# Tail of the final RMSNorm: last row and its mean square handled in two column halves, output rows reshared between Vector and Pool

A Trainium2 kernel in raw Bass, reviewed for correctness before it was run.

## The reference

~~~python
import math
import jax, jax.numpy as jnp
from jax import lax
import numpy as np
D_MODEL = 1024
BATCH = 1
SEQ = 512
DEPTH = 2
N_MEM = 256
A_HEADS = 8
A_HEAD_DIM = 64
A_WIDTH = A_HEADS * A_HEAD_DIM
KV_RANK = 128
IDX_HEADS = 8
IDX_DIM = 32
TOPK_MAX = 256
Q_BLOCK = 128
POOL_WINDOWS = (2, 4, 8, 16)
N_POOL_GROUPS = 4
POOL_GROUP = 64
POOL_WIDTH = N_POOL_GROUPS * POOL_GROUP
C_HEADS = 4
C_HEAD_DIM = 64
C_WIDTH = C_HEADS * C_HEAD_DIM
N_BRANCH = 3
REL_BUCKETS = 32
REL_MAX_DIST = 128
D_FF = 2816
EPS = 1e-6
NEG = -1e30
IN_SPLITS = (A_WIDTH, KV_RANK, IDX_HEADS * IDX_DIM, IDX_DIM, IDX_HEADS,
             POOL_WIDTH, C_WIDTH, N_BRANCH * D_MODEL)
IN_WIDTH = sum(IN_SPLITS)
kernel_name = "hybrid_dsa_pool_memattn_macaron"
def _split_points(sizes):
    pts, acc = [], 0
    for s in sizes[:-1]:
        acc += s
        pts.append(acc)
    return pts
def rmsnorm(x, g):
    xf = x.astype(jnp.float32)
    y = xf * lax.rsqrt(jnp.mean(xf * xf, axis=-1, keepdims=True) + EPS)
    return (y * g.astype(jnp.float32)).astype(x.dtype)
def swiglu(x, w_in, w_out):
    a, b = jnp.split(x @ w_in, 2, axis=-1)
    return (jax.nn.silu(a) * b) @ w_out
def t5_bucket(dist):
    max_exact = REL_BUCKETS // 2
    n = jnp.maximum(dist, 0)
    nf = jnp.maximum(n, 1).astype(jnp.float32)
    large = max_exact + (jnp.log(nf / max_exact) / math.log(REL_MAX_DIST / max_exact)
                         * (REL_BUCKETS - max_exact)).astype(jnp.int32)
    large = jnp.minimum(large, REL_BUCKETS - 1)
    return jnp.where(n < max_exact, n, large)
def dsa_attention(q, c_kv, iq, ik, iw, w_uk, w_uv, rel_bias):
    B, S = q.shape[0], q.shape[1]
    k_sel = min(TOPK_MAX, S // 4)
    n_blk = S // Q_BLOCK
    q_lat = jnp.einsum('bshd,rhd->bshr', q, w_uk)
    key_pos = jnp.arange(S)
    scale = A_HEAD_DIM ** -0.5
    idx_scale = IDX_DIM ** -0.5
    w_scale = IDX_HEADS ** -0.5
    def block(i):
        start = i * Q_BLOCK
        qp = start + jnp.arange(Q_BLOCK)
        iq_b = lax.dynamic_slice_in_dim(iq, start, Q_BLOCK, axis=1)
        iw_b = lax.dynamic_slice_in_dim(iw, start, Q_BLOCK, axis=1)
        ql_b = lax.dynamic_slice_in_dim(q_lat, start, Q_BLOCK, axis=1)
        dots = jax.nn.relu(jnp.einsum('bqhd,bkd->bqhk', iq_b, ik) * idx_scale)
        score = jnp.einsum('bqh,bqhk->bqk', iw_b * w_scale, dots).astype(jnp.float32)
        causal = key_pos[None, :] <= qp[:, None]
        score = jnp.where(causal[None], score, -jnp.inf)
        _, idx = lax.top_k(score, k_sel)
        valid = idx <= qp[None, :, None]
        c_sel = jax.vmap(lambda c, j: c[j])(c_kv, idx)
        logits = jnp.einsum('bqhr,bqkr->bqhk', ql_b, c_sel).astype(jnp.float32) * scale
        bias = rel_bias[t5_bucket(qp[None, :, None] - idx)]
        logits = logits + jnp.transpose(bias, (0, 1, 3, 2)).astype(jnp.float32)
        logits = jnp.where(valid[:, :, None, :], logits, NEG)
        p = jax.nn.softmax(logits, axis=-1).astype(c_sel.dtype)
        o_lat = jnp.einsum('bqhk,bqkr->bqhr', p, c_sel)
        return jnp.einsum('bqhr,rhd->bqhd', o_lat, w_uv)
    out = lax.map(block, jnp.arange(n_blk))
    return jnp.moveaxis(out, 0, 1).reshape(B, S, A_WIDTH)
def pool_mixer(z, w_pool, pool_scale):
    B, S, C = z.shape
    zf = z.astype(jnp.float32)
    cs = jnp.cumsum(zf, axis=1)
    wmax = max(POOL_WINDOWS)
    cs_pad = jnp.pad(cs, ((0, 0), (wmax, 0), (0, 0)))
    pos = jnp.arange(1, S + 1, dtype=jnp.float32)
    outs = []
    for g, w in enumerate(POOL_WINDOWS):
        lo, hi = g * POOL_GROUP, (g + 1) * POOL_GROUP
        win_sum = cs[:, :, lo:hi] - cs_pad[:, wmax - w: wmax - w + S, lo:hi]
        count = jnp.minimum(pos, float(w))[None, :, None]
        pooled = win_sum / count - zf[:, :, lo:hi]
        outs.append(jnp.einsum('bsc,cd->bsd', pooled.astype(z.dtype), w_pool[g]))
    return jnp.concatenate(outs, axis=-1) * pool_scale
def mem_attention(qc, mem_n, w_mem_kv):
    B, S = qc.shape[0], qc.shape[1]
    M = mem_n.shape[1]
    k, v = jnp.split(mem_n @ w_mem_kv, 2, axis=-1)
    q = qc.reshape(B, S, C_HEADS, C_HEAD_DIM)
    k = k.reshape(B, M, C_HEADS, C_HEAD_DIM)
    v = v.reshape(B, M, C_HEADS, C_HEAD_DIM)
    logits = jnp.einsum('bshd,bmhd->bhsm', q, k).astype(jnp.float32) * C_HEAD_DIM ** -0.5
    p = jax.nn.softmax(logits, axis=-1).astype(v.dtype)
    return jnp.einsum('bhsm,bmhd->bshd', p, v).reshape(B, S, C_WIDTH)
def setup_inputs(seed: int = 0) -> dict:
    key = jax.random.key(seed)
    ks = jax.random.split(key, 24)
    f32 = jnp.float32
    L = DEPTH
    def nrm(k, shape, fan_in):
        return jax.random.normal(k, shape, f32) * fan_in ** -0.5
    def gain(k, shape):
        return 1.0 + 0.05 * jax.random.normal(k, shape, f32)
    return {
        "x": jax.random.normal(ks[0], (BATCH, SEQ, D_MODEL), f32),
        "mem": jax.random.normal(ks[1], (BATCH, N_MEM, D_MODEL), f32),
        "rel_bias": 0.5 * jax.random.normal(ks[2], (REL_BUCKETS, A_HEADS), f32),
        "ffn1_norm": gain(ks[3], (L, D_MODEL)),
        "ffn1_w_in": nrm(ks[4], (L, D_MODEL, 2 * D_FF), D_MODEL),
        "ffn1_w_out": nrm(ks[5], (L, D_FF, D_MODEL), D_FF),
        "mix_norm": gain(ks[6], (L, D_MODEL)),
        "w_in": nrm(ks[7], (L, D_MODEL, IN_WIDTH), D_MODEL),
        "kv_norm": gain(ks[8], (L, KV_RANK)),
        "w_uk": nrm(ks[9], (L, KV_RANK, A_HEADS, A_HEAD_DIM), KV_RANK),
        "w_uv": nrm(ks[10], (L, KV_RANK, A_HEADS, A_HEAD_DIM), KV_RANK),
        "w_pool": nrm(ks[11], (L, N_POOL_GROUPS, POOL_GROUP, POOL_GROUP), POOL_GROUP),
        "pool_scale": gain(ks[12], (L, POOL_WIDTH)),
        "mem_norm": gain(ks[13], (L, D_MODEL)),
        "w_mem_kv": nrm(ks[14], (L, D_MODEL, 2 * C_WIDTH), D_MODEL),
        "w_branch_a": nrm(ks[15], (L, A_WIDTH, D_MODEL), A_WIDTH),
        "w_branch_b": nrm(ks[16], (L, POOL_WIDTH, D_MODEL), POOL_WIDTH),
        "w_branch_c": nrm(ks[17], (L, C_WIDTH, D_MODEL), C_WIDTH),
        "w_out": nrm(ks[18], (L, D_MODEL, D_MODEL), D_MODEL),
        "ffn2_norm": gain(ks[19], (L, D_MODEL)),
        "ffn2_w_in": nrm(ks[20], (L, D_MODEL, 2 * D_FF), D_MODEL),
        "ffn2_w_out": nrm(ks[21], (L, D_FF, D_MODEL), D_FF),
        "final_norm": gain(ks[22], (D_MODEL,)),
    }
def reference(x, mem, rel_bias, ffn1_norm, ffn1_w_in, ffn1_w_out, mix_norm, w_in, kv_norm,
              w_uk, w_uv, w_pool, pool_scale, mem_norm, w_mem_kv, w_branch_a, w_branch_b,
              w_branch_c, w_out, ffn2_norm, ffn2_w_in, ffn2_w_out, final_norm):
    B, S, D = x.shape
    split_pts = _split_points(IN_SPLITS)
    h = x
    for l in range(DEPTH):
        h = h + 0.5 * swiglu(rmsnorm(h, ffn1_norm[l]), ffn1_w_in[l], ffn1_w_out[l])
        u = rmsnorm(h, mix_norm[l])
        q_a, c_kv, iq, ik, iw, z_pool, q_c, gate_pre = jnp.split(u @ w_in[l], split_pts, axis=-1)
        q_a = q_a.reshape(B, S, A_HEADS, A_HEAD_DIM)
        c_kv = rmsnorm(c_kv, kv_norm[l])
        iq = iq.reshape(B, S, IDX_HEADS, IDX_DIM)
        y_a = dsa_attention(q_a, c_kv, iq, ik, iw, w_uk[l], w_uv[l], rel_bias)
        y_b = pool_mixer(z_pool, w_pool[l], pool_scale[l])
        y_c = mem_attention(q_c, rmsnorm(mem, mem_norm[l]), w_mem_kv[l])
        g = jax.nn.sigmoid(gate_pre).reshape(B, S, N_BRANCH, D)
        merged = (g[:, :, 0] * (y_a @ w_branch_a[l])
                  + g[:, :, 1] * (y_b @ w_branch_b[l])
                  + g[:, :, 2] * (y_c @ w_branch_c[l]))
        h = h + merged @ w_out[l]
        h = h + 0.5 * swiglu(rmsnorm(h, ffn2_norm[l]), ffn2_w_in[l], ffn2_w_out[l])
    return rmsnorm(h, final_norm)
_drawn_inputs = setup_inputs
def setup_inputs(seed=0):
    import zlib
    import numpy as np
    out = dict(_drawn_inputs(seed))
    spreads = {}
    factors = {'kv_norm': 4.947, 'mem_norm': 8.0}
    for name, (base, spread) in spreads.items():
        noise = np.random.default_rng([zlib.crc32(name.encode()), seed]).standard_normal(out[name].shape)
        drawn = base * np.exp(spread * noise) if base else spread * noise
        out[name] = __import__('jax').numpy.asarray(drawn.astype(out[name].dtype))
    for name, factor in factors.items():
        out[name] = (out[name] * factor).astype(out[name].dtype)
    return out
~~~

## The kernel before

This version passed the check below.

Parts that the change does not touch are left out, as marked.

~~~python
import math
from contextlib import ExitStack
import numpy as np
import concourse.bass as bass
from concourse import mybir
F32 = mybir.dt.float32
F32R = mybir.dt.float32r
ALU = mybir.AluOpType
ACT = mybir.ActivationFunctionType
AX = mybir.AxisListType
P = 128
D = 1024
T = 512
L = 2
M = 256
KD = D // P
QB = T // P
H = 8
HD = 64
R = 128
IH = 8
ID = 32
CH = 4
TOPK = 128
FF = 2816
FC = FF // P
BUCKETS = 32
MAXDIST = 128
EPS = 1e-6
NEG = -1e30
ABOVE_ALL = 3e38
PICKED = -3e38
WINDOWS = (2, 4, 8, 16)
WMAX = max(WINDOWS)
RAW_SLOTS, SPLIT_SLOTS, BANKS = 2, 4, 4
HALF = (12, 10)
U_FFN = 2 * sum(HALF) + 2 * 16
C_FFN = 2 * sum(HALF) + 2 * 8
U_MEM, C_MEM = U_FFN, C_FFN
U_IN, C_IN = U_MEM + 4, C_MEM + 4
N_IN = 20
U_GBC, C_GBC = U_IN + N_IN, C_IN + N_IN
U_BA, C_BA = U_GBC + 3 * KD, C_GBC + 4 * KD
U_WO, C_WO = U_BA + KD, C_BA + KD
U_FFN2, C_FFN2 = U_WO + KD, C_WO + KD
UNITS, CHUNKS = U_FFN2 + U_FFN, C_FFN2 + C_FFN
assert UNITS % SPLIT_SLOTS == 0 and CHUNKS % BANKS == 0
G_MIX, G_FFN2, G_NEXT, G_MEM, G_KV, G_POOL = 0, 8, 16, 24, 32, 33
W_POOL, W_UK, W_UV, N_PAR = 35, 163, 675, 1187
K_ID, K_ONE, K_CAUSAL, K_COUNT, K_GAIN, N_CONST = 0, 128, 256, 384, 416, 424
N_SCORES = 3 * IH
NBIAS = 384
X_BESIDE_UNITS = 5
N_WARM = 7
FIRST_PIECES = 4
LAST_BY_VECTOR = (4, 5, 6, 7, 2, 3)
LAST_BY_POOL = (0, 1)
def attention_steps():
    s = [("C", qb, hp) for qb in range(QB) for hp in range(2)] + [("Q", 0, 0)]
    late = None
    for qb in range(QB):
        a = [("A", qb, h) for h in range(H)]
        if late:
            a.insert(3, late)
        if qb + 1 < QB:
            a += [("N", 0, 0)] * int(qb > 0) + [("Q", qb + 1, 0)]
        if qb == 0:
            a += [("B", 0, 0), ("B", 1, 0)]
        late = ("U", qb, 0)
        s += a
    return s + [("N", 0, 0)] * 3 + [late]
STEPS = attention_steps()
SOFTMAX = [i for i, s in enumerate(STEPS) if s[0] in "AC"]
N_SOFT = len(SOFTMAX)
KIND_INDEX = [sum(1 for t in STEPS[:i] if t[0] == s[0]) for i, s in enumerate(STEPS)]
FIRST_STEPS, FIRST_TWO = 6, 14
AFTER = 8
SCORES_BESIDE = {5: (3, 5, 7), 6: (0, 7), 7: (1, 3, 5, 7), 8: (7,), 9: (1, 3, 5, 7), 10: (7,),
                 11: (1, 3, 5, 7), 12: (7,), 13: (1, 3, 5, 7)}
STEPLESS = (0,)
MEANS_AT = {("in", slot): piece for piece, slot in enumerate((11, 13, 14, 15, 16))}
# ... lines 82 to 122 left out
SLOTS, PLAN = slot_plan()
# ... lines 124 to 136 left out
S_USES = s_uses()
S_INDEX = {u: n for n, u in enumerate(S_USES)}
# ... lines 139 to 165 left out
def trunk(nc, xT, memT, wA, wB0, wB1, wM, wR, par, const, hot, out, bias_once, bias_rows):
    ctx = ExitStack()
    with ctx:
        def sb(name, shape, dt=F32, scope=ctx):
            return scope.enter_context(nc.sbuf_tensor(name, shape, dt))
        def sem(name):
            return ctx.enter_context(nc.semaphore(name))
# ... lines 173 to 255 left out
        pt = sg
        misc = ta
        iwT = probs[0:8, 1, :]
        ckv_sq = probs[:, 0, :]
        ckv_rms = probs[:, 2, :]
        ident = cst[:, K_ID:K_ID + P]
        ones = cst[:, K_ONE:K_ONE + P]
        causal = cst[:, K_CAUSAL:K_CAUSAL + P]
        bias_scratch = near_bias[:, :, :].rearrange("p a t -> p (a t)")
        hot_rel = bias_scratch[0:BUCKETS, 0:NBIAS + H]
        hot_sb = bias_scratch[0:BUCKETS, 0:NBIAS]
        rel_sb = bias_scratch[0:BUCKETS, NBIAS:NBIAS + H]
        bias_table = bias_scratch[0:H, 4 * P:4 * P + NBIAS]
        def masks(qb):
            return causal if qb == 0 else picks[qb][:, :]
        def gain(at, k):
            return pr[:, bass.ds(at + k, 1)]
        bank = [ctx.enter_context(nc.psum_tensor(f"bank{i}", [P, 512], F32)) for i in range(BANKS)]
        sbank = [ctx.enter_context(nc.psum_tensor(f"sbank{i}", [P, 512], F32)) for i in range(2)]
        tbank = ctx.enter_context(nc.psum_tensor("tbank", [P, 512], F32))
        obank = ctx.enter_context(nc.psum_tensor("obank", [P, 512], F32))
        const_loaded = sem("const_loaded")
        gain_loaded = sem("gain_loaded")
        warm_ready = sem("warm_ready")
        first_piece = sem("first_piece")
        piece_high = sem("piece_high")
        rel_loaded = sem("rel_loaded")
        x_loaded = [sem(f"x_loaded{k}") for k in range(KD)]
        mem_loaded = sem("mem_loaded")
        par_loaded = sem("par_loaded")
        raw_landed = [sem(f"raw_landed{s}") for s in range(RAW_SLOTS)]
        rounded = sem("rounded")
        split_done = sem("split_done")
        unit_used = sem("unit_used")
        evacuated = sem("evacuated")
        sigmoid_ready = sem("sigmoid_ready")
        scaled = sem("scaled")
        gated = sem("gated")
        hidden_high = sem("hidden_high")
        h_added = sem("h_added")
        u_high = sem("u_high")
        squared = sem("squared")
        u_ready = sem("u_ready")
# ... lines 299 to 354 left out
        scalar_step = sem("scalar_step")
        def unit_at(l, u):
            return l * UNITS + (u + 1 + SPLIT_SLOTS)
        def chunk_at(l, c):
# ... lines 359 to 364 left out
        class Steps:
            def __init__(self, eng, s):
                self.eng, self.s, self.n = eng, s, 0
            def done(self, ins):
                self.n += 1
                ins.then_inc(self.s, 1)
# ... lines 371 to 379 left out
        def _(sp):
# ... lines 381 to 393 left out
            def layer(l):
                def units(src, per_layer, first, count, cols, unit, skip=0):
                    with sp.Fori(skip, count // RAW_SLOTS) as j:
                        for s in range(RAW_SLOTS):
# ... lines 398 to 431 left out
            for n, k in enumerate(LAST_BY_VECTOR):
                sp.wait_ge(out_ready, n + 1)
                sp.dma_start(out[:, k, :], gate_a[:, k, :]).then_inc(out_stored[k], 16)
            for k in LAST_BY_VECTOR:
                sp.wait_ge(out_stored[k], 16)
        @block.gpsimd
        def _(pool):
            for _s in range(RAW_SLOTS):
                pool.sem_inc(split_done, 1)
            def split(l, group, unit, w, cols):
                slot = w % RAW_SLOTS
                pool.wait_ge(raw_landed[slot], (l * (UNITS // RAW_SLOTS) + group) * 16 + 16)
                apart(pool, (unit_used, unit + 1))
                pool.tensor_scalar(wH[:, w, 0:cols], raw[:, slot, 0:cols], 1.0, 0.0, ALU.mult, ALU.add
                                   ).then_inc(rounded, 1)
                pool.wait_ge(rounded, unit + 1)
                pool.tensor_tensor(wL[:, w, 0:cols], raw[:, slot, 0:cols], wH[:, w, 0:cols].bitcast(F32),
                                   ALU.subtract).then_inc(split_done, 1)
            def split_pieces(l, s):
                slot, w = s % RAW_SLOTS, s
                unit = l * UNITS + s
                pool.wait_ge(raw_landed[slot], (l * (UNITS // RAW_SLOTS) + s // RAW_SLOTS) * 16 + 16)
                apart(pool, (unit_used, unit + 1))
                for piece, cols in enumerate((slice(0, 4 * P), slice(4 * P, 8 * P))):
                    high = pool.tensor_scalar(wH[:, w, cols], raw[:, slot, cols], 1.0, 0.0, ALU.mult, ALU.add)
                    high.then_inc(piece_high, 1)
                    pool.wait_ge(piece_high, l * (2 * FIRST_PIECES) + (2 * s + piece + 1))
                    low = pool.tensor_tensor(wL[:, w, cols], raw[:, slot, cols], wH[:, w, cols].bitcast(F32),
                                             ALU.subtract)
                    low.then_inc(first_piece if piece == 0 else split_done, 1)
                pool.sem_inc(rounded, 1)
            with pool.Fori(0, L) as l:
                def units(first, count, cols, skip=0):
                    with pool.Fori(skip, count // SPLIT_SLOTS) as j:
                        for s in range(SPLIT_SLOTS):
                            split(l, j * (SPLIT_SLOTS // RAW_SLOTS) + (first + s) // RAW_SLOTS,
                                  l * UNITS + j * SPLIT_SLOTS + (first + s), s, cols)
                def ffn_units(first):
                    if first == 0:
                        for s in range(FIRST_PIECES):
                            split_pieces(l, s)
                    units(first, 24, 1024, skip=int(first == 0))
                    units(first + 24, 16, 768)
                    units(first + 40, 20, 1024)
                    units(first + 60, 16, 640)
                ffn_units(0)
                units(U_MEM, 24, 1024)
                with pool.Fori(0, 2) as j:
                    for i in range(12):
                        split(l, j * (12 // RAW_SLOTS) + (U_GBC + i) // RAW_SLOTS, l * UNITS + j * 12 + (U_GBC + i),
                              (U_GBC + i) % SPLIT_SLOTS, 1024 if i % 3 < 2 else 512)
                units(U_BA, KD, 512)
                units(U_WO, KD, 1024)
                ffn_units(U_FFN2)
            pool.wait_ge(norm_taken, L * 5 + 2)
            for k in LAST_BY_POOL:
                pool.tensor_tensor(gate_a[:, k, :], h[:, k, :], rms[:, :], ALU.mult).then_inc(out_ready_pool, 1)
        @block.tensor
        def _(pe):
            for _s in range(SPLIT_SLOTS):
                pe.sem_inc(unit_used, 1)
            pe.sem_inc(norm_taken, 1)
            def take_unit(unit):
                pe.wait_ge(split_done, unit + 1 + RAW_SLOTS)
            def free_bank(chunk):
                pe.wait_ge(evacuated, chunk + 1)
            def exact(dst, w, tiles, hi, lo, first=True, last=True, before=None, within=None):
                for i, (t, k) in enumerate(tiles):
                    if before:
                        before(k)
                    a, b = wH[:, w, t * P:(t + 1) * P], wL[:, w, t * P:(t + 1) * P]
                    pe.matmul(dst, a, hi[:, k, :], start=first and i == 0, stop=False)
                    pe.matmul(dst, b, hi[:, k, :], start=False, stop=False)
                    mm = pe.matmul(dst, a, lo[:, k, :], start=False, stop=last and i == len(tiles) - 1)
                    if within and i in within:
                        within[i]()
                return mm
            def mean_square(weights, src, n, cols=T):
                pe.wait_ge(norm_taken, n)
                pe.matmul(obank[:, 0:cols], weights, src[:, 0:cols], start=True, stop=True).then_inc(norm_mean, 1)
            def rows_later(dst, w, ready, high, low):
                for k in range(KD):
# ... lines 514 to 525 left out
            pe.wait_ge(rel_loaded, 16)
            pe.matmul(tbank[0:H, 0:NBIAS], rel_sb, hot_sb, start=True, stop=True).then_inc(bias_full, 1)
            for l in range(L):
                def ffn(unit, chunk, u_from, ssq_count, norm_n):
                    def hidden(j, u, c, first):
                        for i in range(4):
# ... lines 532 to 539 left out
                            if first and i == 0:
                                rows_later(bank[i][:, :], i, weights,
                                           lambda k: pe.wait_ge(u_high, l * 24 + (u_from + k + 1)),
                                           lambda k: pe.wait_ge(u_ready, l * 24 + (u_from + k + 1))
                                           ).then_inc(unit_used, 1)
                                continue
                            exact(bank[i][:, :], i, [(k, k) for k in range(KD)], u0H, u0L,
                                  before=weights).then_inc(unit_used, 1)
                            if first and i == 1:
                                pe.wait_ge(weights_set, 3)
                                pe.wait_ge(ssq_added, l * 24 + ssq_count)
                                mean_square(over_d[:, :], ssq, l * 5 + norm_n)
                    def outs(u, c, n_hid, hid_chunk):
                        half = n_hid // 2
                        with pe.Fori(0, 2) as j:
                            for i in range(4):
                                free_bank(l * CHUNKS + j * 4 + (c + i))
                                for part_ in range(2):
# ... lines 558 to 563 left out
                                    exact(bank[i][:, :], (2 * i + part_) % SPLIT_SLOTS, tiles, hidH, hidL, first=part_ == 0,
                                          last=part_ == 1, before=ready).then_inc(unit_used, 1)
                    hidden(0, unit, chunk, True)
                    with pe.Fori(1, HALF[0] // 2) as j:
# ... lines 568 to 747 left out
                for at in SLOTS:
                    kind, i = at
                    if kind == "in":
# ... lines 751 to 758 left out
                        exact(bank[(C_IN + cof) % BANKS][:, :], (U_IN + off) % SPLIT_SLOTS,
                              [(k, k) for k in range(KD)], u1H, u1L, before=ready,
                              within=small_steps(PLAN[at])).then_inc(unit_used, 1)
                    else:
                        take_unit(l * UNITS + (U_GBC + 3 * i + 2))
# ... lines 764 to 769 left out
                        exact(bank[c % BANKS][:, :], w, [(0, 4), (1, 5)], yH, yL)
                        exact(bank[(c + 1) % BANKS][:, :], w, [(2, 6), (3, 7)], yH, yL).then_inc(unit_used, 1)
                    if at == ("in", 2):
                        apart(pe, (ik_ready, l * 3 + 3))
# ... lines 774 to 786 left out
                        if tile == AFTER:
                            step(n)
                for f in range(KD):
                    take_unit(l * UNITS + (U_BA + f))
                    free_bank(l * CHUNKS + (C_BA + f))
                    if f == 0:
                        pe.wait_ge(ya_ready, l * 4 + 4)
                    exact(bank[(C_BA + f) % BANKS][:, :], (U_BA + f) % SPLIT_SLOTS, [(k, k) for k in range(4)],
                          yaH, yaL).then_inc(unit_used, 1)
                for f in range(KD):
                    take_unit(l * UNITS + (U_WO + f))
                    free_bank(l * CHUNKS + (C_WO + f))
                    ready = None
                    if f == 0:
                        def ready(k):
                            pe.wait_ge(evacuated, chunk_at(l, C_BA + k))
                    exact(bank[(C_WO + f) % BANKS][:, :], (U_WO + f) % SPLIT_SLOTS, [(k, k) for k in range(KD)],
                          u1H, u1L, before=ready).then_inc(unit_used, 1)
                ffn(U_FFN2, C_FFN2, 16, 24, 5)
            pe.wait_ge(norm_taken, L * 5 + 1)
            pe.wait_ge(ssq_added, L * 24 + 7)
            pe.matmul(obank[:, :], over_d[:, :], ssq[:, :], start=True, stop=False)
            pe.wait_ge(squared, L * 24 + 8)
            pe.matmul(obank[:, :], over_d[:, :], ta[:, :], start=False, stop=True).then_inc(norm_mean, 1)
        @block.scalar
        def _(act):
            own = Steps(act, scalar_step)
            def root(n, dst, cols=T):
                act.preload_act_table_set("natural_log_exp_and_others")
                act.wait_ge(weights_set, 3)
                act.wait_ge(norm_mean, n)
                own.done(act.activation(dst, obank[:, 0:cols], ACT.Ln, bias=eps[:, 0:1]))
                own.wait()
                act.activation(dst, dst, ACT.Exp, scale=-0.5).then_inc(norm_root, 1)
            for k in range(X_BESIDE_UNITS):
                act.dma_start(h[:, k, :], xT[:, k, :]).then_inc(x_loaded[k], 16)
            act.preload_act_table_set("sigmoid_and_others")
            act.wait_ge(gain_loaded, 16)
            def first_square(k):
                if k >= 2:
                    act.wait_ge(ssq_added, k - 1)
                act.activation(sbank[k % 2][:, :], h[:, k, :], ACT.Square).then_inc(squared, 1)
            for k in range(KD):
                act.wait_ge(x_loaded[k], 16)
                act.activation(u0H[:, k, :], h[:, k, :], ACT.Copy,
                               scale=cst[:, K_GAIN + k:K_GAIN + k + 1]).then_inc(u_high, 1)
                if k < 4:
                    first_square(k)
            for k in range(4, KD):
                first_square(k)
            act.wait_ge(bias_full, 1)
            act.activation(bias_table, tbank[0:H, 0:NBIAS], ACT.Copy).then_inc(bias_copied, 1)
            act.wait_ge(bias_copied, 1)
            act.dma_start(bias_once, bias_table).then_inc(bias_stored, 16)
# ... lines 841 to 844 left out
            for l in range(L):
                def ffn(chunk, hid_from, root_n, hi, g, n_from):
# ... lines 847 to 857 left out
                    if chunk == 0:
# ... lines 859 to 863 left out
                        for k in range(KD):
                            if k >= 2:
                                act.wait_ge(mem_ssq, l * KD + (k - 1))
                            act.activation(sbank[k % 2][:, 0:M], mem[:, k, :], ACT.Square).then_inc(mem_squared, 1)
                        root(l * 5 + 2, mem_rms[:, :], M)
                        act.preload_act_table_set("sigmoid_and_others")
                    with act.Fori(0, HALF[1] // 2) as j:
                        hidden(j, hid_from + HALF[0])
                def last_half(chunk, n_from, g, hi):
                    with act.Fori(0, 2) as j:
                        for i in range(4):
                            n = l * 24 + j * 4 + (n_from + i + 1)
                            apart(act, (h_added, n - KD))
                            act.activation(hi[:, bass.ds(j * 4 + i, 1), :].rearrange("p a t -> p (a t)"),
                                           bank[i][:, :], ACT.Copy, scale=gain(g, j * 4 + i)).then_inc(u_high, 1)
                            apart(act, (evacuated, chunk_at(l, chunk + 52 + i) + j * 4), (ssq_added, n - 2))
                            act.activation(sbank[i % 2][:, :], h[:, bass.ds(j * 4 + i, 1), :].rearrange("p a t -> p (a t)"),
                                           ACT.Square).then_inc(squared, 1)
                ffn(0, 0, 1, u1H, G_MIX, 8)
                act.wait_ge(mem_normed, l + 1)
                for k in range(KD):
                    act.activation(mem_hi[:, k, :], mem[:, k, :], ACT.Copy,
                                   scale=pr[:, G_MEM + k:G_MEM + k + 1]).then_inc(mem_high, 1)
                last_half(0, 8, G_MIX, u1H)
                root(l * 5 + 3, rms[:, :])
# ... lines 889 to 944 left out
                def take_values(i):
# ... lines 946 to 953 left out
                    elif b % 4 == 3:
                        act.wait_ge(v_full, l * N_SOFT + (m + 1))
                        act.activation(olat[b // 4], obank[:, :], ACT.Copy).then_inc(olat_ready, 1)
                def gate(at):
                    c = N_IN + 4 * ((at - N_IN) // 2) + (at - N_IN) % 2
                    g = gate_bc[:, at % 2, :]
                    act.wait_ge(evacuated, chunk_at(l, C_IN + c))
                    own.done(act.activation(g, g, ACT.Exp, scale=-1.0))
                    own.wait()
                    own.done(act.activation(g, g, ACT.Ln, bias=cst[:, K_ONE:K_ONE + 1]))
                    own.wait()
                    act.activation(g, g, ACT.Exp, scale=-1.0).then_inc(gate_exp, 1)
                def step(i, gate_at=None):
                    if i >= 3 and i - 3 in SOFTMAX:
                        for v in both(i - 3, 1):
# ... lines 969 to 977 left out
                def score(s):
# ... lines 979 to 981 left out
                    act.activation(sbank[n % 2][:, 0:width], sbank[n % 2][:, 0:width], ACT.Relu,
                                   scale=ID ** -0.5).then_inc(relu_ready, 1)
                for at in SLOTS:
                    kind, i = at
# ... lines 986 to 994 left out
                    if at == ("in", 1):
                        act.wait_ge(evacuated, chunk_at(l, C_IN + 1))
                        act.activation(ckv_sq, ckv[:, :], ACT.Square).then_inc(ckv_squared, 1)
                    if at == ("in", 2):
                        root(l * 5 + 4, ckv_rms)
# ... lines 1000 to 1015 left out
                        step(n, gate_at)
                    if gate_at is not None and not end:
                        gate(gate_at)
                for f in range(KD):
                    act.activation(gate_a[:, f, :], gate_a[:, f, :], ACT.Sigmoid).then_inc(gate_ready, 1)
                for f in range(KD):
                    act.wait_ge(merged_sum, l * KD + (f + 1))
                    act.activation(u1H[:, f, :], bank[(C_BA + f) % BANKS][:, :], ACT.Copy).then_inc(merged_high, 1)
                for k in range(KD):
                    src = bank[(C_WO + k) % BANKS][:, :]
                    act.wait_ge(h_added, l * 24 + (8 + k + 1))
                    act.activation(u0H[:, k, :], src, ACT.Copy,
                                   scale=pr[:, G_FFN2 + k:G_FFN2 + k + 1]).then_inc(u_high, 1)
                    act.wait_ge(evacuated, chunk_at(l, C_WO + k))
                    act.wait_ge(ssq_added, l * 24 + (16 + k - 1))
                    act.activation(sbank[k % 2][:, :], h[:, k, :], ACT.Square).then_inc(squared, 1)
                ffn(C_FFN2, sum(HALF), 5, u0H, G_NEXT, 24)
                if l < L - 1:
                    last_half(C_FFN2, 24, G_NEXT, u0H)
                else:
                    act.preload_act_table_set("natural_log_exp_and_others")
                    for k in range(KD):
                        act.wait_ge(h_added, l * 24 + (16 + k + 1))
                        if k >= 2 and k < KD - 1:
                            act.wait_ge(ssq_added, l * 24 + (24 + k - 1))
                        act.activation(sbank[k % 2][:, :] if k < KD - 1 else ta[:, :], bank[k % BANKS][:, :],
                                       ACT.Square).then_inc(squared, 1)
                        if k < 4:
                            act.activation(h[:, k, :], bank[k % BANKS][:, :], ACT.Copy,
                                           scale=gain(G_NEXT, k)).then_inc(evacuated, 1)
                own.restart()
            root(L * 5 + 1, rms[:, :])
            for n, k in enumerate(LAST_BY_POOL):
                act.wait_ge(out_ready_pool, n + 1)
                act.dma_start(out[:, k, :], gate_a[:, k, :]).then_inc(out_stored[k], 16)
            for k in LAST_BY_POOL:
                act.wait_ge(out_stored[k], 16)
        @block.vector
        def _(dve):
            own = Steps(dve, vector_step)
            for _b in range(BANKS):
                dve.sem_inc(evacuated, 1)
            def inverse_rms(n, dst, cols=T):
                mean = obank[:, 0:cols]
                dve.wait_ge(norm_root, n)
                own.done(dve.scalar_tensor_tensor(mean, mean, EPS, dst, ALU.add, ALU.mult))
                own.wait()
                own.done(dve.scalar_tensor_tensor(mean, mean, -0.5, dst, ALU.mult, ALU.mult))
                own.wait()
                own.done(dve.scalar_tensor_tensor(dst, mean, 1.5, dst, ALU.add, ALU.mult))
                own.wait()
                dve.sem_inc(norm_taken, 1)
            dve.memset(over_d[:, :], 1.0 / D).then_inc(weights_set, 1)
            dve.memset(over_r[:, :], 1.0 / R).then_inc(weights_set, 1)
            dve.memset(eps[:, :], EPS).then_inc(weights_set, 1)
            dve.memset(ta[:, :], 0.0).then_inc(warm_ready, 1)
            own.done(dve.memset(ssq[:, :], 0.0))
            own.wait()
            dve.wait_ge(gain_loaded, 16)
            def first_low(k):
                dve.wait_ge(x_loaded[k], 16)
                dve.wait_ge(u_high, k + 1)
                dve.scalar_tensor_tensor(u0L[:, k, :], h[:, k, :], cst[:, K_GAIN + k:K_GAIN + k + 1],
                                         u0H[:, k, :].bitcast(F32), ALU.mult, ALU.subtract).then_inc(u_ready, 1)
            def first_sum(k):
                dve.wait_ge(squared, k + 1)
                if k:
                    dve.wait_ge(ssq_added, k)
                dve.tensor_tensor(ssq[:, :], sbank[k % 2][:, :], ssq[:, :], ALU.add).then_inc(ssq_added, 1)
            for k in range(KD):
                first_low(k)
# ... lines 1087 to 1092 left out
            for l in range(L):
                def ffn(unit, chunk, hid_from, norm_n):
                    def hidden(j, u, c, hid):
                        for i in range(2):
                            n = l * 44 + j * 2 + (hid + i + 1)
                            a, b = bank[2 * i][:, :], bank[2 * i + 1][:, :]
                            dve.wait_ge(unit_used, unit_at(l, u + 2 * i) + j * 4)
                            dve.tensor_tensor(a, a, rms[:, :], ALU.mult).then_inc(scaled, 1)
                            dve.wait_ge(unit_used, unit_at(l, u + 2 * i + 1) + j * 4)
                            own.done(dve.tensor_tensor(b, b, rms[:, :], ALU.mult))
                            dve.wait_ge(sigmoid_ready, n)
                            dve.tensor_tensor(ta[:, :], a, sg[:, 0, :], ALU.mult).then_inc(evacuated, 1)
                            own.wait()
                            dve.wait_ge(evacuated, chunk_at(l, c + 2 * i) + j * 4)
                            dve.tensor_tensor(b, b, ta[:, :], ALU.mult).then_inc(gated, 1)
                            dve.wait_ge(hidden_high, n)
                            kk = bass.ds(j * 2 + i, 1)
# ... lines 1110 to 1117 left out
                    if unit == 0:
                        own.done(dve.memset(ssq[:, 0:M], 0.0))
                        own.wait()
                        for k in range(KD):
                            dve.wait_ge(mem_squared, l * KD + (k + 1))
# ... lines 1123 to 1126 left out
                    with dve.Fori(0, 2) as j:
                        for i in range(4):
                            dve.wait_ge(unit_used, unit_at(l, unit + 24 + 2 * i + 1) + j * 8)
                            row = h[:, bass.ds(j * 4 + i, 1), :].rearrange("p a t -> p (a t)")
                            dve.scalar_tensor_tensor(row, bank[i][:, :], 0.5, row, ALU.mult, ALU.add
# ... lines 1132 to 1138 left out
                    own.done(dve.memset(ssq[:, :], 0.0))
                def finish_h(k, ps, sq, scale, n, g, hi, lo):
                    row = (lambda t: t[:, k, :]) if isinstance(k, int) else (
                        lambda t: t[:, bass.ds(k, 1), :].rearrange("p a t -> p (a t)"))
                    dve.scalar_tensor_tensor(ps, ps, scale, row(h), ALU.mult, ALU.add).then_inc(h_added, 1)
                    dve.wait_ge(h_added, n - KD)
                    dve.wait_ge(u_high, n)
                    dve.scalar_tensor_tensor(row(lo), ps, gain(g, k), row(hi).bitcast(F32),
                                             ALU.mult, ALU.subtract).then_inc(u_ready, 1)
                    dve.tensor_copy(row(h), ps).then_inc(evacuated, 1)
                    dve.wait_ge(squared, n)
                    dve.wait_ge(ssq_added, n - 1)
                    dve.tensor_tensor(ssq[:, :], sq, ssq[:, :], ALU.add).then_inc(ssq_added, 1)
                def last_half(unit, n_from, g, hi, lo):
                    own.restart()
# ... lines 1154 to 1317 left out
                for at in SLOTS:
# ... lines 1319 to 1324 left out
                    if kind == "in":
                        off = i if i < N_IN else N_IN + 3 * ((i - N_IN) // 2) + (i - N_IN) % 2
                        cof = i if i < N_IN else N_IN + 4 * ((i - N_IN) // 2) + (i - N_IN) % 2
                        src = bank[(C_IN + cof) % BANKS][:, :]
                        dve.wait_ge(unit_used, unit_at(l, U_IN + off))
                        if i == 0:
                            dve.tensor_tensor(misc[0:40, :], src[0:40, :], rms[0:40, :], ALU.mult
# ... lines 1332 to 1335 left out
                        else:
                            dst = (ckv[:, :] if i == 1 else iq[:, i - 2, :] if i < 4 else q[:, i - 6, :] if i < 10
                                   else z[:, i - 10, :] if i < 12 else gate_a[:, i - 12, :] if i < N_IN
                                   else gate_bc[:, i % 2, :])
                            dve.tensor_tensor(dst, src, rms[:, :], ALU.mult).then_inc(evacuated, 1)
                    else:
                        dve.wait_ge(unit_used, unit_at(l, U_GBC + 3 * i + 2))
                        c = C_GBC + 4 * i + 2
                        dve.wait_ge(gate_exp, l * 16 + (2 * i + 2))
# ... lines 1345 to 1347 left out
                        own.done(dve.tensor_tensor(last, last, gate_bc[:, 1, :], ALU.mult))
                        own.wait()
                        dve.wait_ge(evacuated, chunk_at(l, c))
                        dve.tensor_tensor(part[:, i, :], last, ta[:, :], ALU.add).then_inc(evacuated, 1)
                    if at == ("in", 2):
                        dve.wait_ge(ik_ready, l * 3 + 3)
# ... lines 1354 to 1356 left out
                        dve.tensor_scalar(iw[:, :, :].rearrange("p a b -> p (a b)"), tbank[:, 0:QB * IH],
                                          IH ** -0.5, None, ALU.mult).then_inc(iw_ready, 1)
                        dve.wait_ge(iw_ready, l + 1)
                    if at in (("in", 2), ("in", 3)):
# ... lines 1361 to 1379 left out
                for f in range(KD):
                    merged = bank[(C_BA + f) % BANKS][:, :]
                    dve.wait_ge(unit_used, unit_at(l, U_BA + f))
                    dve.wait_ge(gate_ready, l * KD + (f + 1))
                    own.done(dve.tensor_tensor(merged, merged, gate_a[:, f, :], ALU.mult))
                    if f:
                        merged_low(f - 1)
                    own.wait()
                    if f == 0:
                        dve.wait_ge(evacuated, chunk_at(l, C_BA - 1))
                    dve.tensor_tensor(merged, merged, part[:, f, :], ALU.add).then_inc(merged_sum, 1)
                merged_low(KD - 1)
                own.done(dve.memset(ssq[:, :], 0.0))
                own.restart()
                for k in range(KD):
                    dve.wait_ge(unit_used, unit_at(l, U_WO + k))
                    finish_h(k, bank[(C_WO + k) % BANKS][:, :], sbank[k % 2][:, :], 1.0,
                             l * 24 + (16 + k + 1), G_FFN2, u0H, u0L)
                ffn(U_FFN2, C_FFN2, sum(HALF), 5)
                if l < L - 1:
                    last_half(U_FFN2, 24, G_NEXT, u0H, u0L)
            own.restart()
            for k in range(KD):
                total = bank[k % BANKS][:, :]
                dve.wait_ge(unit_used, unit_at(L - 1, U_FFN2 + 60 + 2 * k + 1))
                dve.scalar_tensor_tensor(total, total, 0.5, h[:, k, :], ALU.mult, ALU.add).then_inc(h_added, 1)
                if k < KD - 1:
                    dve.wait_ge(squared, L * 24 + (k + 1))
                    dve.wait_ge(ssq_added, L * 24 + k)
                    dve.tensor_tensor(ssq[:, :], sbank[k % 2][:, :], ssq[:, :], ALU.add).then_inc(ssq_added, 1)
            inverse_rms(L * 5 + 1, rms[:, :])
            for k in LAST_BY_VECTOR:
                if k >= 4:
                    dve.scalar_tensor_tensor(gate_a[:, k, :], bank[k % BANKS][:, :], gain(G_NEXT, k), rms[:, :],
                                             ALU.mult, ALU.mult).then_inc(out_ready, 1)
                else:
                    dve.tensor_tensor(gate_a[:, k, :], h[:, k, :], rms[:, :], ALU.mult).then_inc(out_ready, 1)
def tiles(w):
    k, n = w.shape
    return w.reshape(k // P, P, n // P, P).transpose(2, 1, 0, 3)
def lay_out(i):
    a = {n: np.asarray(v) for n, v in i.items()}
    cat, flat = np.concatenate, lambda t: t.reshape(t.shape[0], P, -1)
    wA, wB0, wB1, wM, wR, par = [], [], [], [], [], []
    per_part = lambda g: g.reshape(-1, P).T
    for l in range(L):
        for f in ("ffn1", "ffn2"):
            t = flat(tiles(a[f + "_w_in"][l]))
            wA.append(t.reshape(2, FC, P, -1).transpose(1, 0, 2, 3).reshape(2 * FC, P, -1))
            t = tiles(a[f + "_w_out"][l])
            for dst, x, y in ((wB0, 0, HALF[0]), (wB1, HALF[0], FC)):
                half = t[:, :, x:y].reshape(KD, P, 2, -1).transpose(0, 2, 1, 3)
                dst.append(half.reshape(2 * KD, P, -1))
        w = a["w_in"][l]
# ... lines 1434 to 1458 left out
def kernel(**inputs):
# ... lines 1460 to 1463 left out
    args = [nc.dram_tensor(n, v.shape, F32, kind="ExternalInput").ap() for n, v in arrays.items()]
    out = nc.dram_tensor("outT", (P, KD, T), F32, kind="ExternalOutput").ap()
    bias_once = nc.dram_tensor("bias_once", (H, NBIAS), F32, kind="Internal").ap()
    bias_rows = nc.dram_tensor("bias_rows", (H, P, NBIAS), F32, kind="Internal").ap()
# ... lines 1468 to 1471 left out
~~~

## The change

The change shortens the serial chain at the end of the kernel. The last 128-feature row of the final residual is formed in two column halves. Square, mean, root and Newton refinement then run as a two-stage pipeline over PE, ACT and DVE, with a separate PSUM bank for each half's mean. The root reuses the activation table already preloaded. One more output row moves from the Vector engine to Pool.

~~~diff
--- before.py
+++ after.py
@@ -52,10 +52,11 @@
 NBIAS = 384
 X_BESIDE_UNITS = 5
 N_WARM = 7
 FIRST_PIECES = 4
-LAST_BY_VECTOR = (4, 5, 6, 7, 2, 3)
-LAST_BY_POOL = (0, 1)
+LAST_BY_VECTOR = (4, 5, 6, 7, 3)
+LAST_BY_POOL = (0, 1, 2)
+COLUMN_HALVES = (slice(0, T // 2), slice(T // 2, T))
 def attention_steps():
     s = [("C", qb, hp) for qb in range(QB) for hp in range(2)] + [("Q", 0, 0)]
     late = None
     for qb in range(QB):
@@ -273,8 +274,10 @@
         bank = [ctx.enter_context(nc.psum_tensor(f"bank{i}", [P, 512], F32)) for i in range(BANKS)]
         sbank = [ctx.enter_context(nc.psum_tensor(f"sbank{i}", [P, 512], F32)) for i in range(2)]
         tbank = ctx.enter_context(nc.psum_tensor("tbank", [P, 512], F32))
         obank = ctx.enter_context(nc.psum_tensor("obank", [P, 512], F32))
+        last_means = [obank[:, 0:T // 2], tbank[:, 0:T // 2]]
+        last_row = [sbank[1 - c][:, COLUMN_HALVES[c]] for c in range(2)]
         const_loaded = sem("const_loaded")
         gain_loaded = sem("gain_loaded")
         warm_ready = sem("warm_ready")
         first_piece = sem("first_piece")
@@ -482,9 +485,9 @@
                               (U_GBC + i) % SPLIT_SLOTS, 1024 if i % 3 < 2 else 512)
                 units(U_BA, KD, 512)
                 units(U_WO, KD, 1024)
                 ffn_units(U_FFN2)
-            pool.wait_ge(norm_taken, L * 5 + 2)
+            pool.wait_ge(norm_taken, L * 5 + 3)
             for k in LAST_BY_POOL:
                 pool.tensor_tensor(gate_a[:, k, :], h[:, k, :], rms[:, :], ALU.mult).then_inc(out_ready_pool, 1)
         @block.tensor
         def _(pe):
@@ -804,11 +807,14 @@
                           u1H, u1L, before=ready).then_inc(unit_used, 1)
                 ffn(U_FFN2, C_FFN2, 16, 24, 5)
             pe.wait_ge(norm_taken, L * 5 + 1)
             pe.wait_ge(ssq_added, L * 24 + 7)
-            pe.matmul(obank[:, :], over_d[:, :], ssq[:, :], start=True, stop=False)
-            pe.wait_ge(squared, L * 24 + 8)
-            pe.matmul(obank[:, :], over_d[:, :], ta[:, :], start=False, stop=True).then_inc(norm_mean, 1)
+            for c in range(2):
+                pe.matmul(last_means[c], over_d[:, :], ssq[:, COLUMN_HALVES[c]], start=True, stop=False)
+            for c in range(2):
+                pe.wait_ge(squared, L * 24 + 8 + c)
+                pe.matmul(last_means[c], over_d[:, :], ta[:, COLUMN_HALVES[c]], start=False, stop=True
+                          ).then_inc(norm_mean, 1)
         @block.scalar
         def _(act):
             own = Steps(act, scalar_step)
             def root(n, dst, cols=T):
@@ -1033,19 +1039,25 @@
                 if l < L - 1:
                     last_half(C_FFN2, 24, G_NEXT, u0H)
                 else:
                     act.preload_act_table_set("natural_log_exp_and_others")
-                    for k in range(KD):
+                    for k in range(KD - 1):
                         act.wait_ge(h_added, l * 24 + (16 + k + 1))
-                        if k >= 2 and k < KD - 1:
+                        if k >= 2:
                             act.wait_ge(ssq_added, l * 24 + (24 + k - 1))
-                        act.activation(sbank[k % 2][:, :] if k < KD - 1 else ta[:, :], bank[k % BANKS][:, :],
-                                       ACT.Square).then_inc(squared, 1)
+                        act.activation(sbank[k % 2][:, :], bank[k % BANKS][:, :], ACT.Square).then_inc(squared, 1)
                         if k < 4:
                             act.activation(h[:, k, :], bank[k % BANKS][:, :], ACT.Copy,
                                            scale=gain(G_NEXT, k)).then_inc(evacuated, 1)
+                    for c, cols in enumerate(COLUMN_HALVES):
+                        act.wait_ge(h_added, l * 24 + (24 + c))
+                        act.activation(ta[:, cols], last_row[c], ACT.Square).then_inc(squared, 1)
                 own.restart()
-            root(L * 5 + 1, rms[:, :])
+            for c, cols in enumerate(COLUMN_HALVES):
+                act.wait_ge(norm_mean, L * 5 + 1 + c)
+                own.done(act.activation(rms[:, cols], last_means[c], ACT.Ln, bias=eps[:, 0:1]))
+                own.wait()
+                act.activation(rms[:, cols], rms[:, cols], ACT.Exp, scale=-0.5).then_inc(norm_root, 1)
             for n, k in enumerate(LAST_BY_POOL):
                 act.wait_ge(out_ready_pool, n + 1)
                 act.dma_start(out[:, k, :], gate_a[:, k, :]).then_inc(out_stored[k], 16)
             for k in LAST_BY_POOL:
@@ -1054,10 +1066,10 @@
         def _(dve):
             own = Steps(dve, vector_step)
             for _b in range(BANKS):
                 dve.sem_inc(evacuated, 1)
-            def inverse_rms(n, dst, cols=T):
-                mean = obank[:, 0:cols]
+            def inverse_rms(n, dst, cols=T, mean=None):
+                mean = obank[:, 0:cols] if mean is None else mean
                 dve.wait_ge(norm_root, n)
                 own.done(dve.scalar_tensor_tensor(mean, mean, EPS, dst, ALU.add, ALU.mult))
                 own.wait()
                 own.done(dve.scalar_tensor_tensor(mean, mean, -0.5, dst, ALU.mult, ALU.mult))
@@ -1398,19 +1410,28 @@
                 ffn(U_FFN2, C_FFN2, sum(HALF), 5)
                 if l < L - 1:
                     last_half(U_FFN2, 24, G_NEXT, u0H, u0L)
             own.restart()
-            for k in range(KD):
+            for k in range(KD - 1):
                 total = bank[k % BANKS][:, :]
                 dve.wait_ge(unit_used, unit_at(L - 1, U_FFN2 + 60 + 2 * k + 1))
                 dve.scalar_tensor_tensor(total, total, 0.5, h[:, k, :], ALU.mult, ALU.add).then_inc(h_added, 1)
-                if k < KD - 1:
-                    dve.wait_ge(squared, L * 24 + (k + 1))
-                    dve.wait_ge(ssq_added, L * 24 + k)
-                    dve.tensor_tensor(ssq[:, :], sbank[k % 2][:, :], ssq[:, :], ALU.add).then_inc(ssq_added, 1)
-            inverse_rms(L * 5 + 1, rms[:, :])
+                dve.wait_ge(squared, L * 24 + (k + 1))
+                dve.wait_ge(ssq_added, L * 24 + k)
+                dve.tensor_tensor(ssq[:, :], sbank[k % 2][:, :], ssq[:, :], ALU.add).then_inc(ssq_added, 1)
+            dve.wait_ge(unit_used, unit_at(L - 1, U_FFN2 + 60 + 15))
+            for c, cols in enumerate(COLUMN_HALVES):
+                dve.scalar_tensor_tensor(last_row[c], bank[3][:, cols], 0.5, h[:, KD - 1, cols], ALU.mult, ALU.add
+                                         ).then_inc(h_added, 1)
+            for c, cols in enumerate(COLUMN_HALVES):
+                inverse_rms(L * 5 + 1 + c, rms[:, cols], mean=last_means[c])
             for k in LAST_BY_VECTOR:
-                if k >= 4:
+                if k == KD - 1:
+                    for c, cols in enumerate(COLUMN_HALVES):
+                        scaled_row = dve.scalar_tensor_tensor(gate_a[:, k, cols], last_row[c], gain(G_NEXT, k),
+                                                              rms[:, cols], ALU.mult, ALU.mult)
+                    scaled_row.then_inc(out_ready, 1)
+                elif k >= 4:
                     dve.scalar_tensor_tensor(gate_a[:, k, :], bank[k % BANKS][:, :], gain(G_NEXT, k), rms[:, :],
                                              ALU.mult, ALU.mult).then_inc(out_ready, 1)
                 else:
                     dve.tensor_tensor(gate_a[:, k, :], h[:, k, :], rms[:, :], ALU.mult).then_inc(out_ready, 1)
~~~

## The check

The check is the build for the chip, then a run in the instruction-level simulator with its race detector on. The run must end, and the outputs must be finite and agree with the reference within bounds. The ways it can end:

A. it passes
B. a data race: two accesses to the same memory (SBUF, PSUM or DRAM) that nothing orders, a PSUM bank conflict among them
C. a semaphore race: a wait that different increments can meet, or an increment or clear that is not ordered with a wait and can change what the wait sees
D. deadlock or hang: instructions wait on each other for ever, whether the build finds the cycle, the simulator stops, or the run times out
E. NaN or inf turns up in an output or on the way
F. wrong values: finite, but they differ from the reference by more than the check allows
G. a read of memory that was never written or still holds another tile's data, or an access out of bounds
H. the build refuses the kernel: no space, an operand or instruction that the hardware rules do not allow, or a check of the builder such as low-precision accumulation
I. the chip stops the program with an error

## The review, before the run

Counts come first, because the halves add increments.

**h_added.** It stands at l·24+16 when the tail starts (l = L-1). Rows 0–6 raise it to l·24+23 and the two halves to 24 and 25. ACT waits `l * 24 + (24 + c)`, which matches.

**squared.** It is L·24 before the tail, L·24+7 after row 6, then +8 and +9. PE waits `L * 24 + 8 + c`, which matches.

**ssq_added.** DVE still adds seven rows, and PE waits L·24+7.

**norm_mean, norm_root.** Each now receives L·5+1 and L·5+2. ACT waits `L * 5 + 1 + c`, and `inverse_rms(L * 5 + 1 + c, ...)` waits the same values.

**norm_taken.** One initial PE increment plus L·5 plus two gives L·5+3. Pool's wait was raised to `L * 5 + 3`, so it reads `rms` only after both halves are refined.

**out_ready, out_ready_pool.** Vector has five rows with one increment each. Row 7 increments only on its second half, so it is still the fourth. Pool has three. The two tuples cover rows 0–7 once each.

**PSUM scratch for row 7.** `last_row[0]` is `sbank[1][:, 0:256]` and `last_row[1]` is `sbank[0][:, 256:512]`.
- The last reader of sbank[1] is DVE's row-5 add. DVE waited for it through `dve.wait_ge(ssq_added, L * 24 + k)` at k=6.
- ACT's row-6 write of sbank[0] is covered by the wait on `squared`.
- DVE's row-6 add reads sbank[0], and the second half overwrites part of it two DVE instructions later with no wait. This is a write after a read on one in-order engine, not a read of an unfinished write.
- While ACT squares sbank[1], DVE writes sbank[0]. The crossed index `1 - c` keeps them in different banks.

**Mean banks.** obank is guarded by norm_taken, as before. tbank is new here. Its attention-phase readers on DVE and ACT all precede the instructions behind ssq_added = L·24+7, directly or through `squared`. The two open accumulation groups are in different banks, so neither `start=True` clears the other's bits. PE on tbank, ACT `Ln` on obank, then DVE on obank beside ACT on tbank never share a bank.

**Row 7 input.** `bank[3]` is ready at unit U_FFN2+75, the same unit as `60 + 2 * k + 1` at k=7. Each DVE instruction has one PSUM input; `h` or `rms` is the other. DVE reads `last_row` again only after norm_root, which follows h_added through ACT and PE.

**Missing increment.** The first half of `gate_a[:, 7, ...]` has no `then_inc`; SP relies on the second half's. DVE completes in order. The passing kernel depends on the same rule: ACT's `Square` read of `bank[k]` is released to PE only by the later Copy's `evacuated`. `finish_h` likewise releases two reads with the increment on the second.

**ta and rms.** ACT writes the second half of `ta` while PE reads the first, and the columns are disjoint. ACT's `Ln`/`Exp` on rms[:, 256:512] runs beside DVE on rms[:, 0:256], also disjoint. Each `Exp` follows its `Ln` through `own.wait()`.

**Dropped steps of `root`.** The table set is preloaded before the row loop, and only Square and Copy run in between. `weights_set` was awaited by earlier roots on ACT, so `eps` is ordered.

**Moved row 2.** ACT scales h[:, 2, :] by its gain, since k < 4, so Pool's plain multiply by `rms` is right.

**Deadlock.** PE's unit for row 7 needs ACT's row-3 Copy. That Copy needs only DVE's row-3 sum and earlier adds, so there is no cycle.

**Numerics.** The same sums are taken over the same values; only the columns are split.

The place that deserves the least trust is the unwaited reuse of sbank[0] by the second half after the row-6 add. It matters only if the detector demands a semaphore for a same-engine write after read.

Chances: A 88%, B 6%, C 1%, D 1%, E 0.5%, F 1.5%, G 0.5%, H 1%, I 0.5%.

Forecast: A.

## The result

The version failed with a data race.

~~~text
RaceCondition: Single-core race (core 0)
WRITE(sbank0) without proper synchronization with prior op READ(sbank0) which is DVE instruction #1573, but this WRITE is only synchronized with DVE instructions through #1572.
Prior Instruction I-14663 : DVE TensorTensor wait:S[ssq_added]>=54 out=[dt.float32@ssq_set:[[512, 128], [1, 512]]] in=[dt.float32@sbank0_set:[[512, 128], [1, 512]], dt.float32@ssq_set:[[512, 128], [1, 512]]] op=AluOpType.add  update:S[ssq_added]++1
Current Instruction I-14666 : DVE TensorScalarPtr out=[dt.float32@sbank0_set+256:[[512, 128], [1, 256]]] in=[dt.float32@bank3_set+256:[[512, 128], [1, 256]], 0.5, dt.float32@h_set+3840:[[4096, 128], [1, 256]]] op0=AluOpType.mult reverse0=False op1=AluOpType.add reverse1=False apply_transpose=False is_tensor_scalar_addr=False is_scalar_tensor_tensor=True is_tensor_tensor_scan=False negate_second_output=False  update:S[h_added]++1
~~~

## The repair

A later version passed the same check. Against the failing version:

~~~diff
--- before.py
+++ after.py
@@ -1412,18 +1412,19 @@
                     last_half(U_FFN2, 24, G_NEXT, u0H, u0L)
             own.restart()
             for k in range(KD - 1):
                 total = bank[k % BANKS][:, :]
                 dve.wait_ge(unit_used, unit_at(L - 1, U_FFN2 + 60 + 2 * k + 1))
                 dve.scalar_tensor_tensor(total, total, 0.5, h[:, k, :], ALU.mult, ALU.add).then_inc(h_added, 1)
                 dve.wait_ge(squared, L * 24 + (k + 1))
                 dve.wait_ge(ssq_added, L * 24 + k)
                 dve.tensor_tensor(ssq[:, :], sbank[k % 2][:, :], ssq[:, :], ALU.add).then_inc(ssq_added, 1)
+            dve.wait_ge(ssq_added, L * 24 + 7)
             dve.wait_ge(unit_used, unit_at(L - 1, U_FFN2 + 60 + 15))
             for c, cols in enumerate(COLUMN_HALVES):
                 dve.scalar_tensor_tensor(last_row[c], bank[3][:, cols], 0.5, h[:, KD - 1, cols], ALU.mult, ALU.add
                                          ).then_inc(h_added, 1)
             for c, cols in enumerate(COLUMN_HALVES):
                 inverse_rms(L * 5 + 1 + c, rms[:, cols], mean=last_means[c])
             for k in LAST_BY_VECTOR:
                 if k == KD - 1:
                     for c, cols in enumerate(COLUMN_HALVES):
~~~

## Why

**The fault.** The change makes the Vector engine a writer of the `sbank` banks in the tail. The second half of row 7 goes to `sbank[0][:, 256:512]`, because `last_row = [sbank[1 - c][:, COLUMN_HALVES[c]] for c in range(2)]` gives bank 0 to c = 1. The row-6 add, `dve.tensor_tensor(ssq[:, :], sbank[k % 2][:, :], ssq[:, :], ALU.add)`, reads all 512 columns of the same bank. Nothing makes the second half wait for that add to complete before it writes 256 of those columns.

**Matching the message.** L is 2, so `L * 24 + k` is 54 at k = 6. That identifies the prior instruction, with `wait:S[ssq_added]>=54` and input `sbank0_set`, as the row-6 add. The current instruction reads `h_set+3840`, which is 7·512 + 256, and writes `sbank0_set+256`. It is the c = 1 half of row 7.

**The counts.** `ssq_added` enters the tail at 48, and row k raises it to 49 + k. A wait for 54 therefore proves that the row-5 add is done. The row-6 add raises the count to 55, and in the failing version no DVE line after it waits for 55.

Before the row-6 add, DVE also waits for `squared` at 55. ACT's row-6 Square had itself waited for DVE's row-6 sum, so that sum is known to be complete. In the listing that sum is the Vector instruction just before the add. This fits the tool's statement that the write is synchronized only through #1572 while the read is #1573.

The one wait between that add and the halves is on `unit_used`. It tells DVE that PE has finished the unit for row 7. No PE line shown for that unit waits for the row-6 add, and the tool's coverage limit agrees. PE's wait for `L * 24 + 7` on `ssq_added` comes after the last `ffn`.

The first half is safe by the same arithmetic. It writes `sbank[1]`, whose last DVE reader is the row-5 add, and the wait for 54 covers that add.

**Why the earlier version passed.** In the tail, only ACT wrote `sbank`, and its Squares of rows 2 to 6 waited for `ssq_added`. Row 6, for example, waited for 53, the row-4 add that last read `sbank[0]`. Row 7 was formed in place in `bank[3]` and squared into `ta`, so DVE did not write `sbank` there. The new DVE writes have no counterpart of ACT's guard for the row-6 add.

**The repair.** It adds one line, `dve.wait_ge(ssq_added, L * 24 + 7)`, ahead of both halves. The value is 55, reached only when the row-6 add completes, so the read now precedes the write. This is real ordering by a completion increment; it does not merely hide the access from the checker. It adds no increment, so no other count moves. It cannot deadlock, because the producer is an earlier DVE instruction that does not depend on it.

The line is the whole repair. The changes to the mean banks, the raised Pool wait, the split root and the reshared rows stayed as they were, and the version passed with them.

**Not settled.** No run shows whether the overlap could ever change a value. Placing the wait between the two halves should also suffice, since only the second half needs it; this was not run.

## On a chip

Probably only the checker objects, though no measurement shown covers a Vector write after a Vector read. The Trainium skill's page "VectorE: DVE Perf Modes" reports stale data between back-to-back Vector instructions for a read after a write, and says that one Vector instruction in between removed it. Here the first half of row 7 lies between the row-6 add and the second half, so harm looks unlikely but is not excluded.

## The review in hindsight

The review found the exact place, called it the least trusted and gave B 6%, but chose A. The step that went wrong is: "This is a write after a read on one in-order engine, not a read of an unfinished write." It assumed, without a line to support it, that issue order on one engine is enough for a write after a read.

An earlier bullet of its own list showed the difference. For `sbank[1]` it closed the suspicion with a wait, `dve.wait_ge(ssq_added, L * 24 + k)` at k = 6. For `sbank[0]` it admitted "with no wait" and passed on. Both banks have the same kind of last reader, and only one of those readers is covered by a completion count.

The precedent it used under "Missing increment" concerns something else. There a later instruction's completion increment is awaited by another engine. Here no Vector increment from the row-6 add or later is awaited before the write.

The count checks for `h_added`, `squared`, `norm_mean`, `norm_root` and `norm_taken` were sound, and the repaired version passed with those counts unchanged.

## What to carry to other kernels

When a change makes an engine write a buffer that it also reads, recheck the write after the read on that engine. A guard that makes another engine's writes wait does not by itself order the new ones. For each reused buffer, find the increment of its last reader on each engine and what makes the new write wait for at least that value, counting the number out. In this check, program order on one engine did not replace such a wait, even with another Vector instruction in between.
